# A change to a kernel

A Trainium2 kernel in Tile. Each change is traced through the code before it is run; then its result is given, and at the end why.

## The inputs

From the reference program:

~~~python
D_MODEL = 1024
BATCH = 1
SEQ = 256
DEPTH = 2
MEM_LEN = 256
HEAD_DIM = 64
ROPE_THETA = 10000.0
NORM_EPS = 1e-6
BLOCK = 128
SWA_HEADS = 8
SWA_KV_HEADS = 2
SWA_WINDOW = 128
MLA_HEADS = 8
MLA_Q_RANK = 384
MLA_KV_RANK = 256
MLA_NOPE_DIM = 64
MLA_ROPE_DIM = 32
MLA_V_DIM = 64
A_Q = SWA_HEADS * HEAD_DIM
A_KV = SWA_KV_HEADS * HEAD_DIM
EVEN_IN = A_Q + 2 * A_KV + MLA_Q_RANK + MLA_KV_RANK + MLA_ROPE_DIM
EVEN_SPLITS = [A_Q, A_Q + A_KV, A_Q + 2 * A_KV, A_Q + 2 * A_KV + MLA_Q_RANK,
               A_Q + 2 * A_KV + MLA_Q_RANK + MLA_KV_RANK]
EVEN_OUT = SWA_HEADS * HEAD_DIM + MLA_HEADS * MLA_V_DIM
DIL_HEADS = D_MODEL // HEAD_DIM
DIL_PATTERNS = ((128, 1), (512, 4), (2048, 16))
X_HEADS = 4
X_HEAD_DIM = 128
FFN_HIDDEN = -(-8 * D_MODEL // (3 * 256)) * 256
GRID_W = 64
CTX_LEN = 256
EPS = 1e-6
POOL_WINDOWS = (2, 4, 8, 16)
POOL_GROUPS = 4
POOL_GROUP_DIM = D_MODEL // 16
POOL_WIDTH = POOL_GROUPS * POOL_GROUP_DIM
SGU_CHUNK = 128
SGU_HEADS = 4
NA_KH = 8
def setup_inputs(seed=0):
    out = dict(first_inputs(seed))
    for name, value in second_inputs(seed + 1).items():
        if name != "x":
            out[name + "_2"] = value
    return out
def setup_inputs(seed=0):
    import zlib
    import numpy as np
    out = dict(_drawn_inputs(seed))
    spreads = {}
    factors = {'l0_mix_norm': 8.0,
     'l0_sinks': 7.463,
     'l0_q_norm': 8.0,
     'l0_kv_norm': 8.0,
     'l0_x_norm': 8.0,
     'l0_mem_norm': 8.0,
     'l0_ffn_norm': 6.231,
     'l1_mix_norm': 8.0,
     'l1_x_norm': 8.0,
     'l1_mem_norm': 8.0,
     'l1_ffn_norm': 6.571,
     'ctx_2': 21.48,
     'pool_scale_2': 2.708,
     'na_rpb_2': 7.528,
     'c_ctx_2': 8.0}
    for name, (base, spread) in spreads.items():
        noise = np.random.default_rng([zlib.crc32(name.encode()), seed]).standard_normal(out[name].shape)
        drawn = base * np.exp(spread * noise) if base else spread * noise
        out[name] = jnp.asarray(drawn.astype(out[name].dtype))
    for name, factor in factors.items():
        out[name] = (out[name] * factor).astype(out[name].dtype)
    return out
~~~

## The kernel

This version passes the check below. Parts that the changes do not touch are left out, as marked.

~~~python
from contextlib import ExitStack
import numpy as np
import concourse.bass as bass
import concourse.tile as tile
from concourse import mybir
from concourse._compat import with_exitstack
F32 = mybir.dt.float32
F32R = mybir.dt.float32r
I32 = mybir.dt.int32
AF = mybir.ActivationFunctionType
OP = mybir.AluOpType
AX = mybir.AxisListType
D, T, KD = 1024, 256, 8
# ... lines 14 to 18 left out
VEC = {}
_n = 0
for _name, _w in [("l0_mix_norm", 8), ("l0_q_norm", 3), ("l0_kv_norm", 2), ("l0_x_norm", 8), ("l0_mem_norm", 8),
                  ("l0_ffn_norm", 8), ("l1_mix_norm", 8), ("l1_x_norm", 8), ("l1_mem_norm", 8), ("l1_ffn_norm", 8),
                  ("final_norm", 8), ("c_2", 8), ("c_ctx_2", 8), ("norm1_g_2", 16), ("norm2_g_2", 16),
                  ("b_mod_2", 96), ("pool_scale_2", 4), ("final_g_2", 8)]:
    VEC[_name] = (_n, _w)
    _n += _w
NVEC = _n
# ... lines 28 to 30 left out
def _spec():
# ... lines 32 to 34 left out
    def cut(kt, n, width, kp):
        return [group(kt, _cols(c, c + width), kp) for c in range(0, n, width)]
# ... lines 37 to 40 left out
    s["l0_w_uq"] = cut(3, 768, 384, 2)
    s["l0_w_ukv"] = cut(2, 1024, 512, 2)
    s["l0_w_out"] = cut(8, D, 128, 8)
    s["l1_w_qkv"] = [group(8, _cols(j * D + g * 256, j * D + g * 256 + 256), 4) for g in range(4) for j in range(3)]
    s["l1_w_out"] = cut(8, D, 128, 8)
    for l in ("l0_", "l1_"):
        s[l + "w_xq"] = cut(8, 512, 128, 8)
        s[l + "w_xkv"] = cut(8, 512, 128, 8) + [group(8, _cols(c, c + 256), 4) for c in (512, 768)]
        s[l + "w_xo"] = cut(4, D, 256, 4)
# ... lines 50 to 55 stand in the diff
        w += [group(8, _cols(c, c + 128), 8) for c in (256, 384)]
        w += [group(8, _cols(2304 + j * D + f * 128, 2304 + j * D + f * 128 + 128), 8) for f in range(8) for j in range(3)]
        s["w_in" + l] = w
        s["w_br" + l] = cut(8, D, 128, 8)
# ... lines 60 to 66 stand in the diff
    out, o = [], 0
    for g in SPEC[name]:
        out.append([])
        for k, kt, cols in g:
            out[-1].append((o, k, kt, len(cols)))
            o += 128 * kt * len(cols)
    return out
OFFSETS = {name: _offsets(name) for name in SPEC}
class Block:
    def __init__(self, hi, lo, k0, kt, n):
        self.hi, self.lo, self.k0, self.kt, self.n = hi, lo, k0, kt, n
@with_exitstack
def kernel_body(ctx: ExitStack, tc: tile.TileContext, A: dict, out: bass.AP):
    nc = tc.nc
    PSUM = bass.MemoryType.PSUM
    consts = ctx.enter_context(tc.tile_pool(name="consts", bufs=1))
    small = ctx.enter_context(tc.tile_pool(name="small", bufs=22))
    psum = ctx.enter_context(tc.tile_pool(name="psum", bufs=1, space=PSUM))
    where = {}
    def enter(name, side="left", **bufs):
        st = ExitStack()
        p = st.enter_context(tc.tile_pool(name=name, bufs=1, side=side, reuse_waits="tile"))
        for tag, n in bufs.items():
            where[tag] = (p, n)
        return st, p
# ... lines 92 to 131 stand in the diff
    def mm():
        return bank("mm")
    def sm(n=8):
        return small.tile([128, 8], F32, tag="sm", name="sm")
    def s1(name="s1"):
        return temp("s1", [128, 256], F32, name)
    def s2(name="s2"):
        return temp("s2", [128, 512], F32, name)
    def f(x):
        return x.bitcast(F32)
    def load(dst, name, off, engine):
        n = dst.shape[1]
        engine.dma_start(out=dst, in_=bass.AP(tensor=A[name].tensor, offset=A[name].offset + off, ap=[[n, 128], [1, n]]))
    def pieces(name, group, then=None):
        res = []
        for off, k0, kt, n in OFFSETS[name][group]:
            raw = temp("raw", [128, kt * n])
            load(raw, name, off, nc.sync)
            if then is not None and not res:
                then()
            hi = temp("hi", [128, kt * n], F32R)
            lo = temp("lo", [128, kt * n], F32R)
            split(hi, lo, raw)
            res.append(Block(hi.rearrange("p (k n) -> p k n", k=kt), lo.rearrange("p (k n) -> p k n", k=kt), k0, kt, n))
        return res
    def mm3(ps, ah, al, bh, bl, start, stop, shared=False):
        nc.tensor.matmul(ps, ah, bh, start=start, stop=False, skip_group_check=shared)
        nc.tensor.matmul(ps, ah, bl, start=False, stop=False, skip_group_check=shared)
        return nc.tensor.matmul(ps, al, bh, start=False, stop=stop, skip_group_check=shared)
    def s_block(ps, ws, act, c0=0, n=T, k0=0, start=True, stop=True, shared=False):
# ... lines 162 to 168 left out
    def m_block(ps, ws, act, t, k0=0, whole=None):
# ... lines 170 to 177 left out
    def split(hi, lo, src, scale=None):
# ... lines 179 to 200 left out
    vecs = consts.tile([128, NVEC], F32)
# ... lines 202 to 206 left out
    modT = consts.tile([128, 2, 48, 2], F32)
    def square(src, scale=1.0, tag="sq"):
        q = temp(tag, [128, 256 if tag == "sq1" else 512])[:, :src.shape[1]]
        nc.scalar.activation(q, src, AF.Square, scale=scale)
        return q
    class Squares:
        def __init__(self):
            self.parts = []
        def add(self, src, scale=1.0, alone=False):
# ... lines 216 to 223 left out
        def tile(self, x, fb):
            if fb >= 6:
                self.add(x[:, fb, :], alone=fb == 7)
            elif fb % 2:
                self.add(x[:, fb - 1:fb + 1, :].rearrange("p k n -> p (k n)"))
                if fb == 5:
                    a = self.parts[0]
                    nc.vector.tensor_add(a[:, :256], a[:, :256], a[:, 256:])
                    self.parts[0] = a[:, :256]
    def token_sums(sums, tag="mm", ticks=3):
        ps = bank(tag)
# ... lines 235 to 243 left out
        ps = token_sums(accs, tag, ticks)
# ... lines 245 to 250 left out
        ps = bank(tag)
# ... lines 252 to 259 left out
    def transposed(srcs, n=128):
        ps = bank("sc")
# ... lines 262 to 264 left out
        hi, lo = temp("qk", [128, 512], F32R), temp("qk", [128, 512], F32R)
# ... lines 266 to 287 left out
    def copy_act(dst, src, scale=1.0):
        nc.scalar.activation(dst, src, AF.Copy, scale=scale)
# ... lines 290 to 298 left out
    def score(ps, q, k, r0, nr, qc, kc, t, n=256):
        sl = slice(r0, r0 + nr)
        qs = slice(qc + t * 128, qc + t * 128 + 128)
        return ps, q[0][sl, qs], q[1][sl, qs], k[0][sl, kc:kc + n], k[1][sl, kc:kc + n]
    def transposed_weights(P, kt):
        ps = bank("pv")
        spans, n = [], 0
        for kk in range(2):
            c = (kt + kk) * 128
            ts = [t for t in range(2) if c < P[t].shape[1]]
            spans.append((ts[0] * 128, slice(n, n + 128 * len(ts))))
# ... lines 310 to 313 left out
    def weighted(o, heads):
        total = len(heads[0][1])
        for kt in range(0, total, 2):
            parts = []
            for h, (P, _) in enumerate(heads):
                ps, n, spans = transposed_weights(P, kt)
                p = temp("pp", [128, 512])
                (copy_act, nc.vector.tensor_copy)[h](p[:, :n], ps[:, :n])
                parts.append(p)
            for kk, (q0, cols) in enumerate(spans):
# ... lines 324 to 336 stand in the diff
                w = 128 * (t + 1)
                p = P[h][t] = temp(("p0", "p")[t], [128, w])
                nc.vector.tensor_tensor_reduce(out=p[:, :w], in0=ps[:, t * 256:t * 256 + w], in1=mask[:, t, :w],
                                               scale=-scale, scalar=3e38, op0=OP.add, op1=OP.min,
                                               accum_out=nm[:, 2 * t + h:2 * t + h + 1])
        if sink is not None:
            v = nm[:, :4].rearrange("p (t h) -> p t h", t=2)
            nc.vector.scalar_tensor_tensor(v, sink[:, None, :].to_broadcast([128, 2, 2]), -1.0, v, op0=OP.mult, op1=OP.min)
        for t in range(2):
            w = 128 * (t + 1)
            for h in range(2):
                i = 2 * t + h
                nc.scalar.activation(P[h][t][:, :w], P[h][t][:, :w], AF.Exp, bias=nm[:, i:i + 1], scale=-1.0,
                                     accum_out=l[:, i:i + 1])
        if sink is not None:
            e = sm()
            nc.vector.tensor_add(e[:, :4].rearrange("p (t h) -> p t h", t=2),
                                 nm[:, :4].rearrange("p (t h) -> p t h", t=2),
                                 sink[:, None, :].to_broadcast([128, 2, 2]))
            nc.scalar.activation(e[:, :4], e[:, :4], AF.Exp)
            nc.vector.tensor_add(l[:, :4], l[:, :4], e[:, :4])
        nc.vector.reciprocal(l[:, :4], l[:, :4])
        for t in range(2):
            w = 128 * (t + 1)
            for h in range(2):
                i = 2 * t + h
                nc.vector.tensor_scalar(P[h][t][:, :w], P[h][t][:, :w], l[:, i:i + 1], None, op0=OP.mult)
        o = bank("pv")[:, :256]
        weighted(o, [(P[h], V(h)) for h in range(2)])
        split(dst[0], dst[1], o)
    _, pool = enter("work", raw=3, hi=4, lo=4, s1=4, rows=3, acc=2, sq=2, sq1=3, memc=1)
    ctx.enter_context(_)
# ... lines 369 to 375 stand in the diff
        nc.gpsimd.dma_start(out=m, in_=A["masks"][i])
        return m
    oT = (pool.tile([128, 8, 256], F32R, name="oTh"), pool.tile([128, 8, 256], F32R, name="oTl"))
    mem = {}
    class Normed:
# ... lines 381 to 390 left out
        def add(self, fb):
            self.operand(fb)
            self.square(fb)
    def load_rows(name):
        x = temp("memc", [128, KD, 256])
        for k in range(0, KD, 4):
            nc.sync.dma_start(out=x[:, k:k + 4, :], in_=A[name][:, k:k + 4, :])
        acc = Squares()
        for k in range(KD):
            acc.tile(x, k)
        return x, acc
    def memory():
        mem["n"], macc = load_rows("mem")
        (mrow,) = rows(rstd_cols([macc], "pv", ticks=2), tag="pv")
        for k in range(KD):
# ... lines 406 to 433 left out
        for fb in range(KD):
# ... lines 435 to 444 left out
    def heads64(ps, o=0, n=256):
# ... lines 446 to 452 left out
    def even_mixer(nrm, nxt):
        swa, causal = mask(0), mask(1)
        act = nrm.op
        early = early_blocks(first, act, 288)
        r = rstd_cols([nrm.acc], "pv", ticks=2)
# ... lines 458 to 460 left out
        kt = tok()
# ... lines 462 to 470 left out
        sv = sinks.rearrange("p (i h) -> p i h", h=2)
        for g in range(2):
# ... lines 473 to 478 left out
                ps = mm()
                m_block(ps[:, :256], w, act, t)
                rope_halves(qt[:, t], heads64(ps), 4, 32, tq[:, t, 0:32], tq[:, t, 32:96])
            qT = transposed([lambda t, i=i: qt[:, t, 2 * i:2 * i + 2, :].rearrange("p h c -> p (h c)") for i in range(2)])
# ... lines 483 to 489 stand in the diff
            ps = mm()[:, :256]
            s_block(ps, pieces("l0_w_in", 3 + b), act)
            g = vec("l0_q_norm", b) if b < 3 else vec("l0_kv_norm", b - 3)
            split(cq[0][:, b, :], cq[1][:, b, :], ps, g)
            accs[b >= 3].add(ps, alone=b in (2, 4))
        ps = token_sums(accs)
        rr, x, y = sm(), sm(), sm()
        nc.vector.tensor_mul(rr[:, :2], r[:, :2], r[:, :2])
        for i, n in ((0, 384), (1, 256)):
            nc.vector.scalar_tensor_tensor(x[:, 2 * i:2 * i + 2], ps[:, 2 * i:2 * i + 2], 1.0 / n, rr[:, :2],
                                           op0=OP.mult, op1=OP.mult)
        nc.vector.tensor_scalar(x[:, :4], x[:, :4], EPS, None, op0=OP.add)
        rsqrt(y[:, :4], x[:, :4])
        s = pool.tile([128, 4], F32)
        nc.vector.tensor_mul(s.rearrange("p (a t) -> p a t", a=2), y[:, :4].rearrange("p (a t) -> p a t", a=2),
                             r[:, None, :2].to_broadcast([128, 2, 2]))
        tr = scaled_tables(s, 96, 16, 1.0, "r")
        for g in range(2):
            w = pieces("l0_w_uq", g)
            qt, kt = tok(96), tok(96)
            for t in range(2):
# ... lines 511 to 513 left out
                nc.scalar.activation(qt[:, t, :, 0:64], v[:, :, 0:64], AF.Copy, scale=s[:, t:t + 1])
                rope_halves(qt[:, t, :, 64:96], v[:, :, 64:96], 4, 16, tr[:, t, 0:16], tr[:, t, 16:48])
            w = pieces("l0_w_ukv", g)
            V = values_tile()
            for t in range(2):
                ps = mm()
                m_block(ps, w, cq, t, k0=3)
                v = ps.rearrange("p (h c) -> p h c", c=128)
                nc.scalar.activation(kt[:, t, :, 0:64], v[:, :, 0:64], AF.Copy, scale=s[:, 2 + t:3 + t])
                nc.vector.tensor_copy(kt[:, t, :, 64:96], kr[:, t, None, :].to_broadcast([128, 4, 32]))
                copy_act(V[:, t], v[:, :, 64:128], s[:, 2 + t:3 + t])
            for i in range(2):
# ... lines 526 to 532 stand in the diff
        dil = mask(2)
        act = nrm.op
        def projected(w):
            ps = mm()
            for t in range(2):
# ... lines 538 to 543 left out
        for g in range(4):
# ... lines 545 to 550 left out
            V = values_tile()
            for t in range(2):
                ps = mm()
                m_block(ps[:, :256], w, act, t)
                copy_act(V[:, t], heads64(ps), r[:, t:t + 1])
            for i in range(2):
                qk = transposed([lambda t, x=x: x[:, t, 2 * i:2 * i + 2, :].rearrange("p h c -> p (h c)") for x in (qt, kt)])
                causal_pair(lambda ps, h, t: score(ps, qk, qk, 64 * h, 64, 0, 256, t), dil,
                            lambda h: values_of(V, 2 * i + h),
                            (oT[0][:, 2 * g + i, :], oT[1][:, 2 * g + i, :]))
        memory_kv("l1_", range(4, 6))
        out_proj("l1_w_out", oT, nxt)
    def cross(l, nrm, nxt, hook=None):
# ... lines 564 to 576 left out
        for h in range(X_HEADS):
# ... lines 578 to 585 left out
            P = [temp("p", [128, 256]) for _ in range(2)]
            for t in range(2):
                nc.scalar.activation(P[t], sc[:, t * 256:t * 256 + 256], AF.Exp, bias=nm[:, t:t + 1],
                                     scale=rs[:, t:t + 1], accum_out=ll[:, t:t + 1])
# ... lines 590 to 593 left out
            ps, _, _ = transposed_weights(P, 0)
# ... lines 595 to 609 left out
    def swiglu(l, nrm, nxt, hook=None):
        act = nrm.op
        scale = []
        acc = []
        def hidden(u):
            hid = (temp("qk", [128, 512], F32R), temp("qk", [128, 512], F32R))
            for i in range(2):
# ... lines 617 to 619 left out
                if not scale:
                    scale.extend(rows(rstd_cols([nrm.acc], "sc"), (1.0, 0.5), "sc"))
                    acc.extend(bank(x) for x in ("sc", "sc", "pv", "pv"))
                row, rowh = scale
                g, t, a = s1("g"), s1("t"), s1("a")
                nc.vector.tensor_mul(g, ps[:, :256], row)
                nc.scalar.activation(t, g, AF.Tanh, scale=0.5)
                nc.vector.tensor_mul(a, ps[:, 256:], rowh)
                nc.vector.scalar_tensor_tensor(g, t, 1.0, g, op0=OP.add, op1=OP.mult)
                nc.vector.tensor_mul(a, a, g)
                split(hid[0][:, i * 256:i * 256 + 256], hid[1][:, i * 256:i * 256 + 256], a)
            return u, (hid[0].rearrange("p (k n) -> p k n", k=2), hid[1].rearrange("p (k n) -> p k n", k=2))
        def down(units, last):
            for c in range(2):
                ws = [pieces(l + "w_down", 2 * u + c) for u, _ in units]
                for fb in range(4 * c, 4 * c + 4):
                    ps = acc[fb // 2][:, fb % 2 * 256:fb % 2 * 256 + 256]
                    for (u, hv), wd in zip(units, ws):
                        s_block(ps, wd, hv, fb % 4 * 128, k0=2 * u, start=u == 0 and fb % 2 == 0, stop=u == 10, shared=True)
                    if last:
                        residual(fb, ps, nxt)
        for u in range(9):
            if hook is not None and u == 4:
                hook()
            down([hidden(u)], False)
        down([hidden(9), hidden(10)], True)
    class Final:
        def __init__(self):
            self.acc, self.accg = Squares(), Squares()
# ... lines 649 to 657 stand in the diff
    nc.scalar.activation(sg, cv, AF.Tanh, scale=0.5)
    nc.vector.tensor_scalar(sg, sg, 0.5, 0.5, op0=OP.mult, op1=OP.add)
    nc.vector.tensor_mul(cs[:, :, 22:24], sg, cv)
    m0 = Normed("l0_mix_norm")
    for fb in range(4):
        m0.operand(fb)
    first = pieces("l0_w_in", 2, lambda: nc.sync.dma_start(out=xT[:, 4:8, :], in_=A["x"][:, 4:8, :]))
    for fb in range(4, KD):
        m0.operand(fb)
    for fb in range(KD):
        m0.square(fb)
    pos = pool.tile([128, 2], I32)
    nc.gpsimd.dma_start(out=pos, in_=A["pos"])
    inv = pool.tile([128, 48], F32)
    nc.gpsimd.dma_start(out=inv, in_=A["inv"])
    sinks = pool.tile([128, 8], F32)
    nc.gpsimd.dma_start(out=sinks, in_=A["sinks"])
# ... lines 675 to 677 left out
    for t in range(2):
        nc.vector.tensor_scalar(ang[:, t, :], inv, posf[:, t:t + 1], None, op0=OP.mult)
# ... lines 680 to 683 left out
    nc.vector.tensor_scalar(k, ang, float(1.0 / (2 * np.pi)), MAGIC, op0=OP.mult, op1=OP.add)
    nc.vector.tensor_scalar(k, k, MAGIC, None, op0=OP.subtract)
    c1 = 6.28125
    c2 = float(np.float32(int((2 * np.pi - c1) * 2 ** 21) / 2 ** 21))
# ... lines 688 to 693 left out
    nc.vector.tensor_scalar(w2, ang, float(np.pi / 2), float(-2 * np.pi), op0=OP.is_gt, op1=OP.mult)
    nc.vector.scalar_tensor_tensor(w2, ang, float(np.pi / 2), w2, op0=OP.add, op1=OP.add)
# ... lines 696 to 701 left out
    for o, n, s in ((0, 32, 0), (96, 16, 32)):
        nc.vector.tensor_copy(tab[:, :, o:o + n], tv[:, 0, :, s:s + n])
        nc.vector.tensor_scalar(tab[:, :, o + n:o + 2 * n], tv[:, 1, :, s:s + n], -1.0, None, op0=OP.mult)
        nc.vector.tensor_copy(tab[:, :, o + 2 * n:o + 3 * n], tv[:, 1, :, s:s + n])
    def gains(l, which):
        g = small.tile([128, 8, 2], F32, tag="gain", bufs=4, name="gain")
        o = 24 * which + 8
        v = VEC["norm%d_g_2" % (which + 1)][0] + 8 * l
        nc.vector.scalar_tensor_tensor(g, modT[:, l, o:o + 8, :], 1.0, vecs[:, v:v + 8, None].to_broadcast([128, 8, 2]),
                                       op0=OP.add, op1=OP.mult)
        return g
    def modulated(l, which, fb, s, g, row):
        a = s1("a")
        sh = modT[:, l, 24 * which + fb, s:s + 1]
        nc.vector.scalar_tensor_tensor(a, (xT, mem["n"])[s][:, fb, :], g[:, fb, s:s + 1], row, op0=OP.mult, op1=OP.mult)
        hi, lo = (x[:, fb, s * 256:s * 256 + 256] for x in op)
        nc.scalar.activation(hi, a, AF.Identity, bias=sh, scale=1.0)
        nc.vector.scalar_tensor_tensor(lo, a, sh, f(hi), op0=OP.add, op1=OP.subtract)
    def all_modulated(l, which, stream, acc, tag="mm"):
        (row,) = rows(rstd_cols([acc], tag), tag=tag)
        g = gains(l, which)
# ... lines 723 to 732 stand in the diff
        def keys1():
            memory_operand("l1_")
            memory_kv("l1_", range(4))
        cross("l0_", x0, f0, keys1)
        swiglu("l0_", f0, m1)
        odd_mixer(m1, x1)
        cross("l1_", x1, f1)
        b1.close()
        fin = Final()
        ffn, _ = enter("ffn", qk=4)
        swiglu("l1_", f1, fin, context)
# ... lines 744 to 750 stand in the diff
    sguT = (pool.tile([128, 2, 512], F32R, name="sgh"), pool.tile([128, 2, 512], F32R, name="sgl"))
    axial = pool.tile([128, 2, 2, 128], F32)
    nc.sync.dma_start(out=axial.rearrange("p a b c -> p (a b c)"), in_=A["axial"])
    def layer(l, ns, norm=None):
        N = 256 * ns
        W = str(l)
        ph, pb = enter("mixers%d" % l)
        pm = pb.tile([128, 4, 2, 256], F32, name="pm")
        nc.sync.dma_start(out=pm.rearrange("p a b c -> p (a b c)"), in_=A["pm"])
        bd = pb.tile([128, 2, 128], F32, name="bd")
        nc.sync.dma_start(out=bd, in_=A["wpool"][l])
        sw = pb.tile([128, 2, 256], F32, name="sw")
        nc.sync.dma_start(out=sw, in_=A["sguw"][l])
        sb = pb.tile([128, 2, 128], F32, name="sb")
        nc.sync.dma_start(out=sb, in_=A["sgub"][l])
        pt = pb.tile([128, 2 * ns, 256], F32, name="pt")
        vt = pb.tile([128, 2 * ns, 256], F32, name="vt")
        mv = small.tile([128, 4, 2], F32, tag="mv", bufs=2, name="mv")
        ws = []
        def pooled(ts):
            for t in ts:
                ps = mm()[:, :256]
                m_block(ps, ws[0], op, t)
                nc.scalar.activation(pt[:, t, :], ps, AF.Copy)
        def gated(ts):
            for t in ts:
                ps = mm()[:, :256]
                m_block(ps, ws[1], op, t)
                nc.scalar.activation(vt[:, t, :], ps, AF.Copy)
# ... lines 780 to 799 left out
        for t in range(n):
            nc.vector.tensor_scalar(vt[:, t, :], vt[:, t, :], mv[:, t, 0:1], rv[:, t:t + 1], op0=OP.subtract, op1=OP.mult)
        for j in range(2):
            pl = pb.tile([128, 512], F32, tag="plt", bufs=2, name="plt")
            for s in range(ns):
                ps = bank("sc")[:, :256]
                for kt in range(2):
                    for gi in range(2):
                        nc.tensor.matmul(ps[64 * gi:64 * gi + 64, :],
                                         pt[:, 2 * s + kt, j * 128 + 64 * gi:j * 128 + 64 * gi + 64],
                                         pm[:, 2 * j + gi, kt, :], start=kt == 0, stop=kt == 1, tile_position=(0, 64 * gi))
                nc.scalar.activation(pl[:, s * 256:s * 256 + 256], ps, AF.Copy)
            ps = mm()
            nc.tensor.matmul(ps[:, :N], bd[:, j, :], pl[:, :N], start=True, stop=True)
            split(poolT[0][:, j, :N], poolT[1][:, j, :N], ps[:, :N], vec("pool_scale_2", 2 * l + j))
        for j in range(2):
            m = s2("mix")
            for s in range(ns):
                ps = bank("sc")[:, :256]
                for c in range(2):
                    for h in range(2):
                        nc.tensor.matmul(ps[64 * h:64 * h + 64, c * 128:c * 128 + 128],
                                         vt[:, 2 * s + c, j * 128 + 64 * h:j * 128 + 64 * h + 64],
                                         sw[:, j, h * 128:h * 128 + 128], start=True, stop=True, tile_position=(0, 64 * h))
                nc.vector.tensor_add(m[:, s * 256:s * 256 + 256].rearrange("p (c q) -> p c q", c=2),
                                     ps.rearrange("p (c q) -> p c q", c=2), sb[:, None, j, :].to_broadcast([128, 2, 128]))
            ps = mm()
            s_block(ps[:, :N], pieces("w_in" + W, 8 + j), op, n=N)
            nc.vector.tensor_mul(m[:, :N], m[:, :N], ps[:, :N])
            split(sguT[0][:, j, :N], sguT[1][:, j, :N], m[:, :N])
# ... lines 830 to 835 stand in the diff
            nc.gpsimd.memset(x[:, :, 256:512], 0.0)
        for g in range(2):
            q, k, V = [], [], []
            for s in range(2):
                q.append(pb.tile([128, 2, 4, 64], F32, tag="tok", bufs=4, name="tok"))
                k.append(pb.tile([128, 2, 4, 64], F32, tag="tok", bufs=4, name="tok"))
            for x, a in ((q, 0), (k, 1)):
                w = pieces("w_in" + W, 3 * g + a)
                for s in range(2 if a or ns == 2 else 1):
                    for t in range(2):
# ... lines 846 to 850 left out
                        else:
                            nc.scalar.activation(x[s][:, t].rearrange("p h c -> p (h c)"), ps, AF.Copy,
                                                 scale=1.0 if a else 0.125)
            w = pieces("w_in" + W, 3 * g + 2)
            for s in range(2):
                v = pb.tile([128, 2, 4, 64], F32, tag="v4", bufs=2, name="v4")
                V.append(v)
# ... lines 858 to 861 left out
            for i in range(2):
# ... lines 863 to 867 left out
                P, S = {}, {}
# ... lines 869 to 891 left out
                if ns == 2:
                    nm, la = sm(), sm()
                    P = {}
# ... lines 895 to 897 left out
                    for h in range(2):
                        ps = S[h]
                        u = slice(2 * h, 2 * h + 2)
                        nc.vector.tensor_reduce(out=nm[:, u], in_=ps.rearrange("p (t k) -> p t k", t=2), axis=AX.X, op=OP.max,
                                                negate=True)
                        both = s2("p")
                        for t in range(2):
                            c = 2 * h + t
                            P[h, t] = both[:, t * 256:t * 256 + 256]
                            nc.scalar.activation(P[h, t], ps[:, t * 256:t * 256 + 256], AF.Exp, bias=nm[:, c:c + 1], scale=1.0,
                                                 accum_out=la[:, c:c + 1])
                        nc.vector.reciprocal(la[:, u], la[:, u])
                        for t in range(2):
                            nc.vector.tensor_scalar(P[h, t], P[h, t], la[:, 2 * h + t:2 * h + t + 1], None, op0=OP.mult)
                    o = bank("pv")[:, :256]
                    weighted(o, [((P[h, 0], P[h, 1]), values_of(V[1], 2 * i + h)) for h in range(2)])
                    split(attnT[0][:, 2 * g + i, 256:512], attnT[1][:, 2 * g + i, 256:512], o)
        ph.close()
        ph, pb = enter("gates%d" % l)
        y = (pb.tile([128, KD, N], F32R, name="yh"), pb.tile([128, KD, N], F32R, name="yl"))
        for fb in range(KD):
            wb = pieces("w_br" + W, fb)[0]
            total = None
            for j, (src, k0, kn) in enumerate(((poolT, 0, 2), (sguT, 2, 2), (attnT, 4, 4))):
                ps = mm()
                s_block(ps[:, :N], pieces("w_in" + W, 10 + 3 * fb + j), op, n=N)
                th = s2("gate")
                nc.scalar.activation(th[:, :N], ps[:, :N], AF.Tanh, scale=0.5)
                ps = bank("sc")
                for k_ in range(kn):
                    mm3(ps[:, :N], wb.hi[:, k0 + k_, :], wb.lo[:, k0 + k_, :], src[0][:, k_, :N], src[1][:, k_, :N],
                        k_ == 0, k_ == kn - 1)
                nc.vector.scalar_tensor_tensor(th[:, :N], th[:, :N], 1.0, ps[:, :N], op0=OP.add, op1=OP.mult)
                if total is None:
                    total = th
                else:
                    nc.vector.tensor_add(total[:, :N], total[:, :N], th[:, :N])
            split(y[0][:, fb, :], y[1][:, fb, :], total[:, :N])
        hg = small.tile([128, 8, 2], F32, tag="hg", bufs=2, name="hg")
        nc.vector.tensor_scalar(hg, modT[:, l, 16:24, :], 0.5, None, op0=OP.mult)
        acc = [Squares() for _ in range(ns)]
        def added(fb, ps, s, gain, square=True):
            x = state[s][:, fb, :]
            nc.vector.scalar_tensor_tensor(x, ps, gain, x, op0=OP.mult, op1=OP.add)
            if square:
                acc[s].tile(state[s], fb)
        def part_of(act, s):
            return tuple(x[:, :, s * 256:s * 256 + 256] for x in act)
        def halves(ps):
            return [ps[:, s * 256:s * 256 + 256] for s in range(ns)]
        for fb in range(4 if ns == 2 else 8):
            ps = mm()
            s_block(ps[:, :N], pieces("w_o" + W, fb), y, n=N)
            for s, p in enumerate(halves(ps)):
                added(fb, p, s, hg[:, fb, s:s + 1])
        if ns == 2:
            ws = [pieces("w_o" + W, fb) for fb in range(4, 8)]
            for s in range(ns):
                for fb in range(4, 8):
                    ps = mm()[:, :256]
                    s_block(ps, ws[fb - 4], part_of(y, s))
                    added(fb, ps, s, hg[:, fb, s:s + 1])
# ... lines 960 to 962 left out
        ph.close()
        ph, pb = enter("ff%d" % l)
        acc = [Squares() for _ in range(ns)]
        def relu2(ps, hid, j, cols):
            n = cols.stop - cols.start
            r = s2("relu")[:, :n]
            nc.scalar.activation(r, ps, AF.Relu)
# ... lines 970 to 976 stand in the diff
                ws = [pieces("w_ff1" + W, j) for j in range(4)]
                for s in range(ns):
                    for j in range(4):
                        ps = mm()[:, :256]
                        s_block(ps, ws[j], part_of(op, s))
                        relu2(ps, hid, j, slice(s * 256, s * 256 + 256))
            else:
# ... lines 984 to 990 stand in the diff
                    for i in range(2):
                        fb = 2 * j + i
                        ps = bank(("sc", "pv")[i])
                        s_block(ps[:, :N], w, hid, i * 128, n=N, k0=4 * part)
                        for s, p in enumerate(halves(ps)):
                            added(fb, p, s, modT[:, l, 40 + fb, s:s + 1], part == 7)
            else:
                ws = [pieces("w_ff2" + W, 4 * part + j) for j in range(4)]
                for s in range(ns):
                    for fb in range(8):
                        ps = bank(("sc", "pv")[fb % 2])[:, :256]
# ... lines 1002 to 1008 stand in the diff
    def final_norm():
        g = gains(0, 0)
        fg = vecs[:, VEC["final_norm"][0]:VEC["final_norm"][0] + 8]
        gg = small.tile([128, 8, 2], F32, tag="gain", bufs=4, name="gain")
        nc.vector.tensor_mul(gg, g, fg[:, :, None].to_broadcast([128, 8, 2]))
        ps = token_sums([fin.acc, fin.accg], "pv")
        x, y = sm(), sm()
        nc.vector.tensor_scalar(x[:, 4:6], ps[:, :2], 1.0 / D, EPS, op0=OP.mult, op1=OP.add)
        nc.vector.tensor_scalar(x[:, 2:4], x[:, 4:6], EPS, None, op0=OP.mult)
        nc.vector.tensor_copy(x[:, 0:2], x[:, 4:6])
        nc.vector.scalar_tensor_tensor(x[:, 2:4], ps[:, 2:4], 1.0 / D, x[:, 2:4], op0=OP.mult, op1=OP.add)
        rsqrt(y[:, :4], x[:, :4])
        yl = small.tile([128, 2], F32, tag="yl", bufs=1, name="yl")
        nc.vector.tensor_copy(yl, y[:, :2])
        def finish():
            (row,) = rows(y[:, 2:4], tag="pv")
            for fb in range(KD):
                modulated(0, 0, fb, 0, gg, row)
        def latents():
            (row,) = rows(yl)
            for fb in range(KD):
                nc.vector.scalar_tensor_tensor(xT[:, fb, :], xT[:, fb, :], fg[:, fb:fb + 1], row, op0=OP.mult, op1=OP.mult)
        return finish, latents
    layer(0, 2, final_norm)
    fill.close()
    acc = layer(1, 1)
    ot = temp("memc", [128, 2, D])
    banks = [[bank("mm"), bank("pv")], [bank("mm"), bank("sc")]]
    for fb in range(KD):
        nc.scalar.activation(xT[:, fb, :], xT[:, fb, :], AF.Copy, scale=vec("final_g_2", fb))
    def turn(fbs):
        for fb in fbs:
# ... lines 1041 to 1043 left out
    ps = token_sums([acc])
# ... lines 1045 to 1061 left out
    for k, kt, cols in (p for g in SPEC[name] for p in g):
# ... lines 1063 to 1065 left out
def _constants():
# ... lines 1067 to 1073 left out
    masks = np.stack([swa, causal, dil]).astype(np.float32)
    def freq(n):
        return (10000.0 ** (-np.arange(0, n, 2) / n)).astype(np.float32)
    inv = np.broadcast_to(np.concatenate([freq(64), freq(32)]), (128, 48)).copy()
    t = np.arange(256)
    fr = (10000.0 ** (-np.arange(16) / 16)).astype(np.float32)
    ang = np.concatenate([(t // 64).astype(np.float32)[:, None] * fr, (t % 64).astype(np.float32)[:, None] * fr], 1)
    cos, sin = np.cos(ang.astype(np.float64)), np.sin(ang.astype(np.float64))
    cs = np.concatenate([np.repeat(cos, 2, 1), np.stack([-sin, sin], 2).reshape(256, 64)], 1)
    axial = np.stack([cs * 0.125, cs], 1).reshape(2, 128, 2, 128).transpose(1, 0, 2, 3).reshape(128, -1).astype(np.float32)
    pm = np.zeros((4, 256, 256))
    for g, w in enumerate((2, 4, 8, 16)):
        lo, hi = np.clip(t - w // 2, 0, 256), np.clip(t + w - w // 2, 0, 256)
        pm[g] = ((t[:, None] >= lo) & (t[:, None] < hi)) / (hi - lo) - np.eye(256)
    pm = np.ascontiguousarray(pm.reshape(4, 2, 128, 256).transpose(2, 0, 1, 3)).reshape(128, -1).astype(np.float32)
    return {"axial": axial, "pm": pm, "ident": np.eye(128, dtype=np.float32), "masks": masks, "inv": inv,
            "sel": np.tile(np.eye(32, 24, dtype=np.float32), (4, 1))}
def _layout(I):
    I = {k: np.asarray(v) for k, v in I.items()}
    a = dict(_constants())
    a["x"] = _feature_tiles(I["x"][0])
    a["mem"] = _feature_tiles(I["mem"][0])
    a["ctx"] = _feature_tiles(I["ctx_2"][0])
    a["pos"] = np.ascontiguousarray(I["positions"].reshape(2, 128).T)
    a["sinks"] = np.broadcast_to(I["l0_sinks"][SWA_ORDER], (128, 8)).copy()
    a["vecs"] = np.concatenate([I[n].reshape(-1, 128).T for n in VEC], 1)
    assert a["vecs"].shape[1] == NVEC
    wp = np.zeros((2, 128, 2, 128), np.float32)
    for g in range(4):
# ... lines 1103 to 1108 stand in the diff
    qr, qc = np.divmod(np.arange(256), 64)
    start = np.clip(qc - 8, 0, 48)
    dr = qr[None, :] - qr[:, None] + 7
    dc = qc[None, :] - qc[:, None] + 15
    inside = (qc[None, :] >= start[:, None]) & (qc[None, :] < start[:, None] + 16)
    nab = np.where(inside, I["na_rpb_2"][:, :, dr, np.clip(dc, 0, 30)], np.float32(NEG))
    a["nab"] = np.ascontiguousarray(nab.reshape(2, 4, 2, 2, 128, 256).transpose(0, 1, 3, 4, 2, 5))
    perm = [h * 64 + i for h in SWA_ORDER for i in range(64)] + list(range(512, 1024))
    for name in SPEC:
        if name[-1] in "01" and name.startswith("w_"):
            l = int(name[-1])
            if name.startswith("w_br"):
                w = np.concatenate([I["w_pool_out_2"][l], I["w_sgu_out_2"][l], I["w_attn_out_2"][l]], 0)
            else:
                w = I[name[:-1] + "_2"][l]
        else:
            w = I[name]
# ... lines 1126 to 1142 left out
~~~

## The check

Each version is built for the chip and then run in the instruction-level simulator with its race detector on. The run must end, and the outputs must be finite and agree with the reference within bounds. A version can fail by a data race, a semaphore race, a deadlock, NaN or inf, wrong values, a read of memory that it has not written, or a refusal by the build. The simulator fills memory that was never written with NaN and refuses most reads of bytes that still belong to an earlier tile. Tile gives a tile its slot at its first write; tiles of one tag take their slots in the order in which the code first writes them, while other ready work may be reordered; a deadlock over slots is found when the kernel is built.

## Change 1, to the kernel above

~~~diff
--- before.py
+++ after.py
@@ -50,6 +50,7 @@
         s[l + "w_gate"] = cut(8, FFN, 128, 8)
         s[l + "w_up"] = cut(8, FFN, 128, 8)
         s[l + "w_down"] = [[(2 * j, 2, _cols(c, c + 512))] for j in range(11) for c in (0, 512)]
+    s["w_mod0"] = cut(8, 6 * D, 256, 4)
     for l in ("0", "1"):
         w = [group(8, _cols(768 + j * 512 + g * 256, 768 + j * 512 + g * 256 + 256), 4) for g in range(2) for j in range(3)]
         w += [group(8, _cols(0, 256), 4), group(8, _cols(512, 768), 4)]
@@ -60,7 +61,6 @@
         s["w_o" + l] = cut(8, D, 128, 8)
         s["w_ff1" + l] = cut(8, DFF, 128, 8)
         s["w_ff2" + l] = [[(4 * j, 4, _cols(c, c + 256))] for j in range(8) for c in range(0, D, 256)]
-        s["w_mod" + l] = cut(8, 6 * D, 256, 4)
     return s
 SPEC = _spec()
 def _offsets(name):
@@ -92,40 +92,53 @@
     def temp(tag, shape, dt=F32, name=None):
         p, n = where[tag]
         return p.tile(shape, dt, tag=tag, bufs=n, name=name or tag)
-    def modulation():
-        for l in range(2):
-            for c in range(24):
-                j = c % 12
-                for off, k0, kt, n in OFFSETS["w_mod" + str(l)][c]:
-                    if j == 0 and k0 == 0:
-                        ps = bank("fmm")
-                    w = temp("fraw", [128, kt, n])
-                    load(w.rearrange("p k n -> p (k n)"), "w_mod" + str(l), off, nc.gpsimd)
-                    for k in range(4):
-                        nc.tensor.matmul(ps[32 * k:32 * k + 32, :256], cs[:, k0 + k, 22 - 2 * j:54 - 2 * j], w[:, k, :],
-                                         start=j == 0 and k0 == 0, stop=j == 11 and k0 == 4, tile_position=(0, 32 * k))
-                    if j == 11 and k0 == 4:
-                        m = temp("modrow", [128, 256])
-                        nc.scalar.activation(m, ps[:, :256], AF.Copy)
-                        ps = bank("fmm")
-                        for i in range(2):
-                            nc.tensor.matmul(ps[:, 32 * i:32 * i + 24], m[:, i * 128:i * 128 + 128], sel, start=True, stop=True)
-                        o = VEC["b_mod_2"][0] + 48 * l + 2 * c - 22
-                        nc.vector.tensor_tensor(modT[:, l, 2 * c - 22:2 * c + 2, :].rearrange("p (c i) s -> p i c s", i=2),
-                                                ps[:, :64].rearrange("p (i c s) -> p i c s", i=2, s=2)[:, :, :12, :],
-                                                vecs[:, o:o + 24].rearrange("p (c i) -> p i c", i=2)[:, :, :, None]
-                                                .to_broadcast([128, 2, 12, 2]), op=OP.add)
-                    yield l
-    steps = [None, -1]
-    def tick(n, after):
-        if steps[0] is None:
-            return
-        with tc.issue_after(after.ins):
-            for _ in range(n):
-                steps[1] = next(steps[0], 2)
-    def modulation_until(l):
-        while steps[1] < l:
-            steps[1] = next(steps[0], 2)
+    def modulation_0():
+        for c in range(24):
+            j = c % 12
+            for off, k0, kt, n in OFFSETS["w_mod0"][c]:
+                if j == 0 and k0 == 0:
+                    ps = bank("fmm")
+                w = temp("fraw", [128, kt, n])
+                load(w.rearrange("p k n -> p (k n)"), "w_mod0", off, nc.gpsimd)
+                for k in range(4):
+                    nc.tensor.matmul(ps[32 * k:32 * k + 32, :256], cs[:, k0 + k, 22 - 2 * j:54 - 2 * j], w[:, k, :],
+                                     start=j == 0 and k0 == 0, stop=j == 11 and k0 == 4, tile_position=(0, 32 * k))
+                if j == 11 and k0 == 4:
+                    m = temp("modrow", [128, 256])
+                    nc.scalar.activation(m, ps[:, :256], AF.Copy)
+                    ps = bank("fmm")
+                    for i in range(2):
+                        nc.tensor.matmul(ps[:, 32 * i:32 * i + 24], m[:, i * 128:i * 128 + 128], sel, start=True, stop=True)
+                    o = VEC["b_mod_2"][0] + 2 * c - 22
+                    nc.vector.tensor_tensor(modT[:, 0, 2 * c - 22:2 * c + 2, :].rearrange("p (c i) s -> p i c s", i=2),
+                                            ps[:, :64].rearrange("p (i c s) -> p i c s", i=2, s=2)[:, :, :12, :],
+                                            vecs[:, o:o + 24].rearrange("p (c i) -> p i c", i=2)[:, :, :, None]
+                                            .to_broadcast([128, 2, 12, 2]), op=OP.add)
+                yield True
+    def modulation_1():
+        raw = temp("modraw", [128, 48, 2, 2])
+        for c in range(48):
+            for i in range(2):
+                w = temp("mraw", [128, 512])
+                nc.gpsimd.dma_start(out=w, in_=A["w_mod1"][c, i])
+                for s in range(2):
+                    nc.vector.tensor_tensor_reduce(out=w if s else bank("fmm"), in0=w, in1=silu[s][:, i * 512:i * 512 + 512],
+                                                   scale=1.0, scalar=0.0, op0=OP.mult, op1=OP.add,
+                                                   accum_out=raw[:, c, s, i:i + 1])
+            yield True
+        nc.vector.tensor_tensor(raw[:, :, :, 0], raw[:, :, :, 0], raw[:, :, :, 1], op=OP.add)
+        o = VEC["b_mod_2"][0] + 48
+        nc.vector.scalar_tensor_tensor(modT[:, 1], raw[:, :, :, 0], 0.5, vecs[:, o:o + 48, None].to_broadcast([128, 48, 2]),
+                                       op0=OP.mult, op1=OP.add)
+    steps = [None, None]
+    def tick(n, after, l=0):
+        if n and steps[l] is not None:
+            with tc.issue_after(after.ins):
+                for _ in range(n):
+                    next(steps[l], None)
+    def modulation_done(l):
+        while next(steps[l], False):
+            pass
     BANKS = dict(mm=3, sc=2, pv=2, fmm=1)
     def bank(tag, dt=F32):
         return psum.tile([128, 512], dt, tag=tag, bufs=BANKS[tag], name=tag)
@@ -324,13 +337,13 @@
                 for h, (_, V) in enumerate(heads):
                     nc.tensor.matmul(o[64 * h:64 * h + 64, q0:], V[kt + kk], parts[h][:, cols],
                                      start=kt + kk == 0, stop=kt + kk == total - 1, tile_position=(0, 64 * h))
-    def causal_pair(job, mask, V, dst, scale=1.0, sink=None):
+    def causal_pair(job, mask, V, dst, scale=1.0, sink=None, ticks=0):
         nm, l = sm(), sm()
         P = [[None, None], [None, None]]
         S = [bank("sc") for _ in range(2)]
         for t in range(2):
             i = interleaved([job(S[h][:, t * 256:t * 256 + 256], h, t) for h in range(2)])
-        tick(2, i)
+        tick(ticks, i)
         for h in range(2):
             ps = S[h]
             for t in range(2):
@@ -369,7 +382,9 @@
     op = (pool.tile([128, KD, 512], F32R, name="oph"), pool.tile([128, KD, 512], F32R, name="opl"))
     op1 = tuple(x[:, :, 0:256] for x in op)
     op2 = tuple(x[:, :, 256:512] for x in op)
-    fill, _ = enter("fill", side="right", fraw=3, modrow=1)
+    fill, pool = enter("fill", side="right", fraw=3, modrow=1)
+    sel = pool.tile([128, 24], F32, name="sel")
+    cs = pool.tile([128, KD, 54], F32, name="cs")
     b1, pool = enter("block1", v4=2, tok=2, p=4, p0=4, qk=4, pp=2)
     def mask(i):
         m = pool.tile([128, 2, 256], F32, tag="mask", bufs=2, name="mask")
@@ -483,7 +498,7 @@
             for i in range(2):
                 causal_pair(lambda ps, h, t: score(ps, qT, kT, 64 * h, 64, 256 * i, 0, t), swa,
                             lambda h: values_of(va, h),
-                            (oT[0][:, 2 * g + i, :], oT[1][:, 2 * g + i, :]), sink=sv[:, 2 * g + i, :])
+                            (oT[0][:, 2 * g + i, :], oT[1][:, 2 * g + i, :]), sink=sv[:, 2 * g + i, :], ticks=3)
         cq = [pool.tile([128, 5, 256], F32R, tag="kx", bufs=4, name="cq") for _ in range(2)]
         accs = [Squares(), Squares()]
         for b in range(5):
@@ -526,7 +541,7 @@
                 qk = [transposed([lambda t, x=x, h=h: x[:, t, 2 * i + h, :] for x in (qt, kt)], 96) for h in range(2)]
                 causal_pair(lambda ps, h, t: score(ps, qk[h], qk[h], 0, 96, 0, 256, t), causal,
                             lambda h: values_of(V, 2 * i + h),
-                            (oT[0][:, 4 + 2 * g + i, :], oT[1][:, 4 + 2 * g + i, :]), scale=float(np.float32(96.0 ** -0.5)))
+                            (oT[0][:, 4 + 2 * g + i, :], oT[1][:, 4 + 2 * g + i, :]), scale=float(np.float32(96.0 ** -0.5)), ticks=2)
         memory_kv("l0_")
         out_proj("l0_w_out", oT, nxt)
     def odd_mixer(nrm, nxt):
@@ -649,9 +664,7 @@
         def add(self, fb):
             self.acc.tile(xT, fb)
             self.accg.add(xT[:, fb, :], vec("final_norm", fb), fb == 7)
-    sel = consts.tile([128, 24], F32)
     nc.gpsimd.dma_start(out=sel, in_=A["sel"])
-    cs = consts.tile([128, KD, 54], F32)
     nc.gpsimd.memset(cs, 0.0)
     cv = vecs[:, VEC["c_2"][0]:VEC["c_2"][0] + 16].rearrange("p (s k) -> p k s", s=2)
     sg = small.tile([128, KD, 2], F32, tag="sg", bufs=1, name="sg")
@@ -723,10 +736,10 @@
         for fb in range(KD):
             modulated(l, which, fb, stream, g, row)
     def context():
-        modulation_until(1)
+        modulation_done(0)
         mem["n"], acc = load_rows("ctx")
         all_modulated(0, 0, 1, acc)
-    steps[0] = modulation()
+    steps[0] = modulation_0()
     def block1():
         x0, f0, m1, x1, f1 = (Normed(g) for g in ("l0_x_norm", "l0_ffn_norm", "l1_mix_norm", "l1_x_norm", "l1_ffn_norm"))
         even_mixer(m0, x0)
@@ -744,7 +757,18 @@
         ffn.close()
         return fin
     fin = block1()
+    fill.close()
+    fill, pool = enter("fill1", side="right", mraw=4, modraw=1)
+    silu = [pool.tile([128, D], F32, name="silu%d" % s) for s in range(2)]
     b2, pool = enter("block2", s2=5)
+    steps[1] = modulation_1()
+    def conditions():
+        for s in range(2):
+            nc.gpsimd.dma_start(out=silu[s], in_=A["cond"][s:s + 1, :].to_broadcast([128, D]))
+            for i in range(0, D, 512):
+                t, c = s2("t"), silu[s][:, i:i + 512]
+                nc.scalar.activation(t, c, AF.Tanh, scale=0.5)
+                nc.vector.scalar_tensor_tensor(c, t, 1.0, c, op0=OP.add, op1=OP.mult)
     state = (xT, mem["n"])
     attnT = (pool.tile([128, 4, 512], F32R, name="ath"), pool.tile([128, 4, 512], F32R, name="atl"))
     poolT = (pool.tile([128, 2, 512], F32R, name="plh"), pool.tile([128, 2, 512], F32R, name="pll"))
@@ -830,6 +854,7 @@
         ph.close()
         if norm is not None:
             latents()
+            conditions()
         ph, pb = enter("attn%d" % l, qk=4, pp=2)
         biases = [pb.tile([128, 2, 512], F32, name="bias%d" % t) for t in range(2)]
         for x in biases:
@@ -970,7 +995,7 @@
             hi, lo = (x[:, j, cols] for x in hid)
             nc.scalar.activation(hi, r, AF.Square)
             nc.vector.tensor_mul(r, r, r)
-            nc.vector.tensor_sub(lo, r, f(hi))
+            return nc.vector.tensor_sub(lo, r, f(hi))
         for part in range(8):
             hid = tuple(pb.tile([128, 4, N], F32R, tag="hid", bufs=4, name="hid") for _ in range(2))
             if part == 0 and ns == 2:
@@ -984,7 +1009,9 @@
                 for j in range(4):
                     ps = mm()[:, :N]
                     s_block(ps, pieces("w_ff1" + W, 4 * part + j), op, n=N)
-                    relu2(ps, hid, j, slice(0, N))
+                    i = relu2(ps, hid, j, slice(0, N))
+                    if ns == 2:
+                        tick(2, i, 1)
             if part < 7 or ns == 1:
                 for j in range(4):
                     w = pieces("w_ff2" + W, 4 * part + j)
@@ -1002,7 +1029,7 @@
                         s_block(ps, ws[fb // 2], part_of(hid, s), fb % 2 * 128, k0=4 * part)
                         added(fb, ps, s, modT[:, l, 40 + fb, s:s + 1])
                     if s == 0:
-                        modulation_until(2)
+                        modulation_done(1)
                     all_modulated(l + 1, 0, s, acc[s], ("mm", "pv")[s])
         ph.close()
         return acc[0]
@@ -1103,6 +1130,8 @@
         o = 64 * (g % 2)
         wp[:, o:o + 64, g // 2, o:o + 64] = I["w_pool_2"][:, g]
     a["wpool"] = wp
+    a["w_mod1"] = np.ascontiguousarray(I["w_mod_2"][1].T.reshape(48, 128, 2, 512).transpose(0, 2, 1, 3))
+    a["cond"] = np.stack([I["c_2"].reshape(-1), I["c_ctx_2"].reshape(-1)])
     a["sguw"] = np.ascontiguousarray(I["sgu_w_2"].transpose(0, 3, 1, 2).reshape(2, 128, 2, 256))
     a["sgub"] = np.ascontiguousarray(
         np.repeat(I["sgu_b_2"].reshape(2, 2, 2, 1, 128), 64, 3).reshape(2, 2, 128, 128).transpose(0, 2, 1, 3))
~~~

### Trace

1. The hunks in order.
 - `_spec`: `w_mod0` stays a packed weight; `w_mod1` leaves `SPEC`.
 - `modulation` splits into `modulation_0` (PE, tags `fraw`, `modrow`, bank `fmm`) and `modulation_1` (Vector, tags `mraw`, `modraw`, bank `fmm`). `tick` gains `l`; `modulation_done` replaces `modulation_until`.
 - `causal_pair` gains `ticks`: 3 for the windowed calls, 2 for the latent calls, 0 in the odd mixer.
 - `sel` and `cs` move from `consts` to the right-side pool `fill`.
 - `context` calls `modulation_done(0)`.
 - After `block1`, `fill` closes and `fill1` opens (`mraw=4`, `modraw=1`, two `silu` tiles). `conditions()` is added and called after `latents()`.
 - `relu2` returns an instruction; `tick(2, i, 1)` follows it when `ns == 2`. `modulation_done(1)` precedes layer 1's modulation.
 - The host adds `w_mod1` and `cond`.

2. Layer 0's generator has 24 values of `c`, with two pieces each (k0 = 0 and 4), so 48 yields. At c=0, k0=0 it takes bank `fmm` and starts; at c=11, k0=4 it stops, evacuates, takes `fmm` again and writes `modT[:, 0, 0:24, :]`. At c=23 the slice is 24:48, and `o` = base+24. That is the old arithmetic with l=0. Would stopping early lose a half? `while next(steps[0], False)` continues through every `yield True` to exhaustion, and the last write precedes the last yield. `modulation_done(0)` stands before `all_modulated(0, 0, 1, acc)`. Closed whatever number of ticks ran.

3. Ticks at l=0 after exhaustion: `next(steps[l], None)` returns None and adds nothing. Unseen callers with two arguments still fit `tick(n, after, l=0)`, and with `steps[0]` None the guard returns. Nothing writes `fraw` after `fill.close()`.

4. Lifetime of `sel` and `cs`: both are created before the printed DMA and memset, and `cs[:, :, 22:24]` is written from `sg` before `steps[0]` is set. The last readers are modulation_0's matmuls, all emitted in `context`, inside `block1`. `fill.close()` comes after `fin = block1()`. `_layout` does not need them later. `pool` is rebound to `block1` on the next line, so `mask` and `oT` still land there. Closed.

5. Do the two `silu` tiles share one slot of a bufs=1 pool? They are made in a comprehension with names `silu0` and `silu1`. The kernel's `biases` use the same form, with two tiles live together in a bufs=1 pool, so an explicit name separates the tags. If they did share, the second's first write would wait for ever; the `biases` pair would already show that. Closed by that pair.

6. Host layout. `w_mod_2[1].T` is [6144, 1024]; reshaped (48,128,2,512) and transposed (0,2,1,3), element [c,i,p,k] = W[512i+k, 128c+p]. The DMA of `A["w_mod1"][c, i]` gives [128,512], matching `w`. `silu[s][:, i*512:i*512+512]` indexes the same input features. `SPEC` no longer has `w_mod1`, so the packing loop does not overwrite it. `cond` row 0 is `c_2` and row 1 is `c_ctx_2`, the order of `cv`. How the tensors are declared is left out; `axial` and `wpool` reach `A` through the same dictionary.

7. Arithmetic. `conditions` leaves (tanh(c/2)+1)*c, twice silu. `raw[c,s,0]+raw[c,s,1]` is twice the projection, and 0.5 times it plus `vecs[:, o:o+48]` is right, with `o` = base+48. `vecs` puts 128c+p in column c at partition p, as `raw` does. `tensor_tensor_reduce` with scale 1 and start 0 under add is a sum; `causal_pair` shows the same roles with start 3e38 under min. fp32 throughout.

8. Operands. s=0 writes the product into `bank("fmm")`, fp32 from VectorE, with both tensor inputs in SBUF; the Trainium skill's "PSUM — Partial Sum Buffer" permits 4-byte VectorE writes, and at most one PSUM tensor input. s=1 writes over its own `w` at equal addresses. A two-port mode could break an overlapping in-place operation, but the "VectorE: DVE Perf Modes" page of the Trainium skill gives that mode only to single-source operations. s=0 has read `w` before s=1 overwrites it, and Tile orders that pair. Both inputs start at partition 0, so the quadrant hang does not arise.

9. Who writes `silu` before the first read? `conditions()` is emitted in layer 0 between mixers and attention; the first `next(steps[1])` comes in the ff phase. Each half is loaded, read by Tanh into an `s2` tile (five slots), then updated. All 1024 columns are covered by i=0 and 512. `[s:s+1, :].to_broadcast([128, D])` is a repeated DMA source, which the DMA page allows. Closed.

10. Tick count in ff0. Part 0 takes the first branch with no tick; parts 1 to 7 give 28 calls of two, 56. The first emits c=0, the 48th c=47, the 49th the sum and `modT[:, 1]`. `modulation_done(1)` then finds exhaustion. It would also finish the tail if ticks were short, since False comes only after the final writes. `all_modulated(1, ...)` follows. The part's later `for i in range(2)` rebinds `i` only after the tick used it.

11. Slots and cycles. Per c, two `mraw` tiles; the fifth tile (c=2, i=0) waits for the first's s=1 reduction, emitted two steps earlier. Its DMA is on gpsimd, its readers on Vector, and nothing later is needed for that release. `fmm` has one slot, written by Vector and read by nobody; each next take waits for the previous Vector write, which is earlier in order. The `issue_after` edges point back to a `tensor_sub` that needs no result of `modulation_1`. PE no longer touches `fmm` by then. No cycle, and no collision on the bank.

12. Space. Block1: 1824 bytes (96+1728) move from `consts` to `fill`, so its sum is unchanged. Block2: `mraw` 4×2048=8192, `modraw` 768, `silu` 8192, total 17152; before, 12288+1024 plus 1824 = 15136. Growth is 2016 bytes.
 Largest ff0 sum: `work` is raw 12288, hi and lo 32768, s1 4096, rows 3072 (if 256 wide), acc 4096, sq 4096, sq1 3072, memc 8192, `op` 32768 = 104448. `block2` is 10240+16384+8192+8192+2048 = 45056. `hid` is 4×8192 = 32768. With `fill1` 17152 and `xT` 8192: 207616.
 Visible small items: vecs 932, modT 768, identity 512, sm 704, gain, mv, hg, yl and sg about 550, giving about 211100. The limit is about 212,800, leaving roughly 1.7 KB for left-out constants. Those lines are not printed, so the sum cannot be finished. Attention and gates also print 32768.

13. Weighing. Values, counts, lifetimes and order all close. The riskiest new access is Vector's read of `silu` and its accumulation into `raw` before `modT[:, 1]`; `conditions()` before the ff phase and `modulation_done(1)` before `all_modulated` close it. What remains is the narrow space margin, where no printed line shows an overflow. The forecast is that the version passes, with refusal for space as the main alternative.

Verdict before the run: it passes the check (chance of passing: 80 in 100).

### Result

The version passed the check.

## Why change 1 passed

A near version deadlocked:

~~~text
DeadlockException: Deadlock detected!
Tile cond_9831 (needed by I-9833, InstDMACopy from kernel.py::768) is waiting for a slot of tag 'cond' (without tag= or offset=, a tile's tag is its name) of pool 'fill1' (bufs=1); all of that tag's slots are held by cond_9826.
Tile mraw_13845 (needed by I-13846, InstDMACopy from kernel.py::126) is waiting for a slot of tag 'mraw' (without tag= or offset=, a tile's tag is its name) of pool 'fill1' (bufs=3); all of that tag's slots are held by mraw_13794, mraw_13799, mraw_13840.
[cut]
~~~

From that version to this one (the hunks that bear on the fault; 12 others are left out):

~~~diff
--- before.py
+++ after.py
@@ -134,5 +131,4 @@
         nc.vector.scalar_tensor_tensor(modT[:, 1], raw[:, :, :, 0], 0.5, vecs[:, o:o + 48, None].to_broadcast([128, 48, 2]),
                                        op0=OP.mult, op1=OP.add)
-    silu = []
     steps = [None, None]
     def tick(n, after, l=0):
@@ -763,13 +759,15 @@
     fin = block1()
     fill.close()
-    fill, pool = enter("fill1", side="right", mraw=MR, modraw=1)
-    for s in range(2):
-        c, t = pool.tile([128, D], F32, name="cond"), temp("memc", [128, D]) if 0 else pool.tile([128, D], F32, tag="condt", bufs=1, name="condt")
-        nc.gpsimd.dma_start(out=c, in_=A["cond"][s:s + 1, :].to_broadcast([128, D]))
-        nc.scalar.activation(t, c, AF.Tanh, scale=0.5)
-        nc.vector.scalar_tensor_tensor(c, t, 1.0, c, op0=OP.add, op1=OP.mult)
-        silu.append(c)
+    fill, pool = enter("fill1", side="right", mraw=4, modraw=1)
+    silu = [pool.tile([128, D], F32, name="silu%d" % s) for s in range(2)]
+    b2, pool = enter("block2", s2=5)
     steps[1] = modulation_1()
-    b2, pool = enter("block2", s2=5)
+    def conditions():
+        for s in range(2):
+            nc.gpsimd.dma_start(out=silu[s], in_=A["cond"][s:s + 1, :].to_broadcast([128, D]))
+            for i in range(0, D, 512):
+                t, c = s2("t"), silu[s][:, i:i + 512]
+                nc.scalar.activation(t, c, AF.Tanh, scale=0.5)
+                nc.vector.scalar_tensor_tensor(c, t, 1.0, c, op0=OP.add, op1=OP.mult)
     state = (xT, mem["n"])
     attnT = (pool.tile([128, 4, 512], F32R, name="ath"), pool.tile([128, 4, 512], F32R, name="atl"))
~~~

The easiest place to break was the pair of activation rows that `modulation_1` keeps live together in `fill1`, a pool whose default is one buffer per tag. `silu = [pool.tile([128, D], F32, name="silu%d" % s) for s in range(2)]` gives each its own name. The message states the rule: without `tag=` or `offset=`, a tile's tag is its name.

The near version made both with `name="cond"` and kept them through `silu.append(c)`. Its message says that cond_9831 waits for the only slot, held by cond_9826. The reductions over `silu[0]` come later and alternate with those over `silu[1]` on the same weight tile. So the first tile cannot be released before the second is needed. The jammed `mraw` tiles are likely a consequence: each needs a reduction against the second row before its slot is free. Changing `mraw` from 3 to 4 alone would not free the `cond` slot (not run).

The rest holds by order. `conditions()` stands before the feed-forward ticks that read `silu`. The ticks of parts 1 to 7 exhaust the generator, its final write of `modT[:, 1]` included, before the next layer's `all_modulated`; `modulation_done(1)` stands there as a guard. `modulation_done(0)` drains layer 0's generator inside `block1`, before `fill.close()` ends `sel` and `cs`.

On a chip. No chip run of this version is shown, and a pass in the simulator leaves that open.

The trace in hindsight. The forecast was right. Step 5 decided it: it asked whether the two `silu` tiles share a slot and closed that by their separate names; the near run confirms the rule and the endless wait. Step 4 is false in "all emitted in `context`": the printed ticks emit 4×3 + 4×2 = 20 of the 48 layer 0 steps inside `causal_pair`. All are still inside `block1`, so the closure stands. Steps 6 and 12 rested on left-out lines, the tensor declarations and the remaining constants. The pass settles that the declarations serve and that the space fits, though not the exact margin.

To carry over. When a change keeps several tiles from a comprehension or loop live together in a pool with `bufs=1`, check that each has its own name or tag, or that they share a tag whose `bufs=` is at least their number, and that their first writes precede the generator steps that read them.
